# A change to a kernel

A Trainium2 kernel in raw Bass. Each change is traced through the code before it is run; then its result is given, and at the end why.

## The inputs

From the reference program:

~~~python
D_MODEL = 1024
BATCH = 1
SEQ = 1024
DEPTH = 1
DEC_BATCH = 8
DEC_SEQ = 4
PAST_LEN = 4096
PAGE_SIZE = 128
POOL_WINDOWS = (2, 4, 8, 16)
N_POOL_GROUPS = len(POOL_WINDOWS)
POOL_WIDTH = D_MODEL // 2
POOL_GROUP = POOL_WIDTH // N_POOL_GROUPS
POOL_HIST = max(POOL_WINDOWS) - 1
ATTN_GROUPS = ((128, 1), (512, 4), (2048, 16))
N_ATTN_GROUPS = len(ATTN_GROUPS)
HEAD_DIM = 64
HEADS_PER_GROUP = D_MODEL // 256
GROUP_WIDTH = HEADS_PER_GROUP * HEAD_DIM
ROPE_THETA = 10000.0
QB = 128
D_FF = 11 * D_MODEL // 4
CONV_W = 3
RMS_EPS = 1e-6
GATE_OFF = POOL_WIDTH + 3 * N_ATTN_GROUPS * GROUP_WIDTH
IN_WIDTH = GATE_OFF + 2 * D_MODEL
kernel_name = 'hybrid_pool_dilated_attn_convffn_step'
_drawn_inputs = setup_inputs
def setup_inputs(seed: int = 0) -> dict:
    key = jax.random.key(seed)
    ks = iter(jax.random.split(key, 32))
    def nrm(shape, scale):
        return scale * jax.random.normal(next(ks), shape, jnp.float32)
    wb = [min(w, PAST_LEN) for w, _ in ATTN_GROUPS]
    kvs = (DEPTH, DEC_BATCH)
    hd = (HEADS_PER_GROUP, HEAD_DIM)
    return {
        'x_prompt': nrm((BATCH, SEQ, D_MODEL), 1.0),
        'x_sample': nrm((DEC_BATCH, DEC_SEQ, D_MODEL), 1.0),
        'state_pool': nrm((DEPTH, DEC_BATCH, POOL_HIST, POOL_WIDTH), 1.0),
        'cache_k_w128': nrm(kvs + (wb[0],) + hd, 1.0),
        'cache_v_w128': nrm(kvs + (wb[0],) + hd, 1.0),
        'cache_k_w512': nrm(kvs + (wb[1],) + hd, 1.0),
        'cache_v_w512': nrm(kvs + (wb[1],) + hd, 1.0),
        'cache_k_w2048': nrm(kvs + (wb[2],) + hd, 1.0),
        'cache_v_w2048': nrm(kvs + (wb[2],) + hd, 1.0),
        'state_ffn_conv': nrm((DEPTH, DEC_BATCH, CONV_W - 1, 2 * D_FF), 1.0),
        'norm_mix_pre': 1.0 + nrm((DEPTH, D_MODEL), 0.05),
        'norm_mix_post': 1.0 + nrm((DEPTH, D_MODEL), 0.05),
        'norm_ffn_pre': 1.0 + nrm((DEPTH, D_MODEL), 0.05),
        'norm_ffn_post': 1.0 + nrm((DEPTH, D_MODEL), 0.05),
        'w_in': nrm((DEPTH, D_MODEL, IN_WIDTH), D_MODEL ** -0.5),
        'b_gate': nrm((DEPTH, 2 * D_MODEL), 0.1),
        'pool_w': nrm((DEPTH, N_POOL_GROUPS, POOL_GROUP, POOL_GROUP), POOL_GROUP ** -0.5),
        'pool_scale': 1.0 + nrm((DEPTH, POOL_WIDTH), 0.1),
        'w_branch_pool': nrm((DEPTH, POOL_WIDTH, D_MODEL), POOL_WIDTH ** -0.5),
        'w_branch_attn': nrm((DEPTH, GROUP_WIDTH, D_MODEL), GROUP_WIDTH ** -0.5),
        'w_out': nrm((DEPTH, D_MODEL, D_MODEL), D_MODEL ** -0.5),
        'ffn_w_up': nrm((DEPTH, D_MODEL, 2 * D_FF), D_MODEL ** -0.5),
        'ffn_conv_w': nrm((DEPTH, CONV_W, 2 * D_FF), CONV_W ** -0.5),
        'ffn_conv_b': nrm((DEPTH, 2 * D_FF), 0.02),
        'ffn_w_down': nrm((DEPTH, D_FF, D_MODEL), D_FF ** -0.5),
    }
def setup_inputs(seed=0):
    import zlib
    import numpy as np
    out = dict(_drawn_inputs(seed))
    spreads = {}
    factors = {'ffn_conv_b': 3.542}
    for name, (base, spread) in spreads.items():
        noise = np.random.default_rng([zlib.crc32(name.encode()), seed]).standard_normal(out[name].shape)
        drawn = base * np.exp(spread * noise) if base else spread * noise
        out[name] = __import__('jax').numpy.asarray(drawn.astype(out[name].dtype))
    for name, factor in factors.items():
        out[name] = (out[name] * factor).astype(out[name].dtype)
    return out
~~~

## The kernel

This version passes the check below. Parts that the changes do not touch are left out, as marked.

~~~python
from contextlib import ExitStack
import numpy as np
import concourse.bass as bass
from concourse import mybir
F32 = mybir.dt.float32
F32R = mybir.dt.float32r
ALU = mybir.AluOpType
ACT = mybir.ActivationFunctionType
AX_X = mybir.AxisListType.X
P = 128
D = 1024
KC = D // P
# ... lines 13 to 15 left out
T = TP + TS
# ... lines 17 to 27 left out
FC = F // P
FM, DQ = FC // 2, D // 2
# ... lines 30 to 70 left out
def build(nc, io):
    ctx = ExitStack()
    with ctx:
# ... lines 74 to 248 left out
        row_sum = sb("row_sum", [P, 4, DQ])
# ... lines 250 to 253 left out
        cact = [sb("cact0", [P, T])]
# ... lines 255 to 261 left out
        cact.append(sb("cact1", [P, T]))
# ... lines 263 to 271 left out
        def operand(offset, row, at_row):
            width = [P, at_row + 2, row]
            kinds = (("stage", F32), ("hi", F32R), ("lo", F32R))
            return [at(offset + 4 * 2 * row * i)(f"down_{kind}_{offset}", [P, 2, row], dt)[:, :, 0:DQ] for i, (kind, dt) in enumerate(kinds)]
        d_slots = [operand(offset, row, 0) for offset, row in ((Z, T), (Y, T), (HT + 8704, DQ), (HT + 20992, DQ), (TW, DQ), (TW + 24 * DQ, DQ))]
# ... lines 277 to 284 left out
        s_left = at(Z + 4 * HALF)("s_left", [TS, DQ])
# ... lines 286 to 306 left out
        asum = nc.dram_tensor("asum", (FM, P, 4, DQ), F32, kind="Internal").ap()
# ... lines 308 to 350 left out
        const_in = sem("const_in")
# ... lines 352 to 354 left out
        ident_in = sem("ident_in")
# ... lines 356 to 450 left out
        conv_done = [sem(f"conv_done{s}") for s in range(2)]
        gelu_done = sem("gelu_done")
        act_ready = sem("act_ready")
# ... lines 454 to 479 left out
        pair_step, row_step, row_out = par_turned, ident_in, const_in
        PAIR_STEP, ROW_STEP, ROW_OUT = 1, 16, 16 * 8
# ... lines 482 to 493 left out
        def _(sp):
# ... lines 495 to 717 left out
            def load_down(s):
                n, m = divmod(s, FM)
                even, odd = acts[2 * m * P:(2 * m + 1) * P, :], acts[(2 * m + 1) * P:(2 * m + 2) * P, :]
                rows, weights = ((even[:, 0:DQ], w_dn[2 * m][:, 0:DQ]), (odd[:, 0:DQ], w_dn[2 * m + 1][:, 0:DQ]),
                                 (asum[m, :, 1, :], wsum[m, :, 1, DQ:D]), (asum[m, :, 2, :], wsum[m, :, 0, DQ:D]),
                                 (asum[m, :, 0, :], wsum[m, :, 0, 0:DQ]), (asum[m, :, 3, :], w_dn[2 * m + 1][:, DQ:D]),
                                 (odd[:, DQ:TP], wsum[m, :, 1, 0:DQ]))[n]
# ... lines 725 to 728 left out
                elif n == 2:
                    sp.wait_ge(row_out, ROW_OUT + 16 * (m + 1))
# ... lines 731 to 754 left out
            for s in range(NWD, NDOWN):
# ... lines 756 to 761 left out
                if s == 2 * FM:
                    sp.wait_ge(row_step, ROW_STEP + 4 * FM)
# ... lines 764 to 781 left out
        def _(pool):
# ... lines 783 to 852 left out
                pool.wait_ge(sv_in[0], 16 * (b + 1))
                if b >= 1:
                    pool.wait_ge(c_done, b + 1)
                if b >= 2:
                    pool.wait_ge(s_lo, LO0 + b - 1)
                pool.tensor_tensor(acc[:, :, :].rearrange("p t (h d) -> p t h d", d=DH),
                                   vt[0][:, 0:1, :].rearrange("p t (h d) -> p t h d", d=DH).to_broadcast([P, NT, NH, DH]),
                                   weights(0).rearrange("p (t h) -> p t h", h=NH).unsqueeze(3).to_broadcast([P, NT, NH, DH]),
                                   ALU.mult).then_inc(s_pv, 1)
                for g in range(1, NG):
                    pool.wait_ge(sv_in[g], 16 * (b + 1))
                    v = vt[g][:, :, :].rearrange("p t (h d) -> p (t h) d", d=DH)
                    pool.tensor_tensor(v, v, weights(g).unsqueeze(2).to_broadcast([P, NT * NH, DH]), ALU.mult).then_inc(s_mul, 1)
                    pool.wait_ge(s_mul, MUL0 + 2 * b + g)
                    pool.wait_ge(s_pv, NG * (b + 1) + g)
                    pool.tensor_tensor(acc[:, :, :], acc[:, :, :], vt[g][:, :, :], ALU.add).then_inc(s_pv, 1)
            pool.memset(pick[:, :].bitcast(F32), 0.0).then_inc(pool_set, 1)
            pool.wait_ge(pool_set, 2)
            pool.memset(pick[:, NB:NB + 1].bitcast(F32), 1.0).then_inc(pool_set, 1)
            pool.wait_ge(s_oT, 1)
            pool.dma_start(ats, oacc[:, :]).then_inc(ats_out, 16)
            pool.wait_ge(s_pT_out, 1)
            for b in range(NB):
                cached_values(b)
            def sums(f):
                x11, x12, x21, x22 = (tw_stage[a][:, h * HK:(h + 1) * HK, :] for a in range(2) for h in range(2))
                pool.wait_ge(w_lo, f * 7 + (U0 - 1))
                pool.wait_ge(wq_in[1][0], f * 16 + (WQ0[1] + 16))
                pool.wait_ge(wq_in[1][1], f * 16 + (WQ0[1] + 16))
                pool.tensor_tensor(ws_sum[0][:, :, :], x21, x22, ALU.add).then_inc(w_sum, 1)
                pool.wait_ge(wq_in[0][0], f * 16 + (WQ0[0] + 16))
                pool.wait_ge(w_sum, f * 4 + (U0 + 1))
                pool.tensor_tensor(ws_sum[1][:, :, :], ws_sum[0][:, :, :], x11, ALU.subtract).then_inc(w_sum, 1)
                pool.tensor_tensor(ws_sum[2][:, :, :], x11, x21, ALU.subtract).then_inc(w_sum, 1)
                pool.wait_ge(w_lo, f * 7 + U0)
                pool.wait_ge(wq_in[0][1], f * 16 + (WQ0[0] + 16))
                pool.wait_ge(w_sum, f * 4 + (U0 + 2))
                pool.tensor_tensor(ws_sum[3][:, :, :], x12, ws_sum[1][:, :, :], ALU.subtract).then_inc(w_sum, 1)
            def second_half(i):
                n = ORDER[i]
                a, b = max(n * P - HALF, 0), n * P + tile_of(n)[1] - HALF
                pool.wait_ge(t_step, U0 + 2 * HALF_TILES.index(i) + 2)
                pool.tensor_tensor(t_sum[3][:, :, a:b], t_sum[2][:, :, a:b], h1[:, 0:HK, a:b], ALU.subtract)
                pool.tensor_tensor(t_sum[4][:, :, a:b], h1[:, HK:KC, a:b], t_sum[2][:, :, a:b], ALU.subtract).then_inc(t_sums, 1)
            def pair_sums(m):
                b = PAIR_BUF[m]
                w11, w12, w21, w22 = (w_pair[b][:, x, c * DQ:(c + 1) * DQ] for x in range(2) for c in range(2))
                pool.wait_ge(pair_in[b], PAIR_IN[b] + 32 * pairs_in(m))
                pool.tensor_tensor(w11, w12, w11, ALU.subtract).then_inc(pair_step, 1)
                pool.wait_ge(pair_step, PAIR_STEP + 4 * m + 1)
                pool.tensor_tensor(w12, w22, w12, ALU.subtract).then_inc(pair_step, 1)
                pool.wait_ge(pair_step, PAIR_STEP + 4 * m + 2)
                pool.tensor_tensor(w22, w22, w11, ALU.subtract).then_inc(pair_step, 1)
                pool.wait_ge(pair_step, PAIR_STEP + 4 * m + 3)
                pool.tensor_tensor(w21, w22, w21, ALU.subtract).then_inc(pair_step, 1)
                pool.wait_ge(pair_step, PAIR_STEP + 4 * m + 4)
                for x in range(2):
                    pool.dma_start(wsum[m, :, x, :], w_pair[b][:, x, :]).then_inc(pair_out[b], 16)
            for m in range(8):
                pair_sums(m)
            for i, tile in enumerate(HALF_TILES[:3]):
                pair_sums(8 + i)
                second_half(tile)
            pool.wait_ge(x2_out, 16 * 7 + U0)
            pool.wait_ge(hn_ready[1], 7)
            sums(0)
            pool.wait_ge(o_mm, 9 + 2)
            pool.memset(chist[:, :, :], 0.0).then_inc(pool_set, 1)
            cp = io["conv_p"][0, 0].rearrange("i (a f p) -> i f a p", a=2, p=P)
            cs = io["conv_s"][0].rearrange("b i (a f p) -> (b i) f a p", a=2, p=P)
            def store(i, x, more=True):
                f = i * 2 + x
                pool.wait_ge(act_ready, f + 1)
                pool.dma_start(acts[bass.ds(f * P, P), :], cact[x][:, :]).then_inc(act_out[x], 16)
                if more:
                    sums(f + 2)
                pool.wait_ge(cnat_done, f + 1)
                pool.dma_start(cp[:, bass.ds(f, 1)].rearrange("r o a p -> r (o a) p"), cnat[0:2, :, :]).then_inc(cnat_out, 16)
                pool.dma_start(cs[:, bass.ds(f, 1)].rearrange("r o a p -> r (o a) p"), cnat[2:2 + 2 * NB, :, :])\
                    .then_inc(cnat_out, 16)
# ... lines 933 to 946 stand in the diff
                for x in range(2):
                    store(i, x)
                row_sums(i)
            for x in range(2):
                store(FC // 2 - 1, x, False)
            row_sums(FC // 2 - 1)
        @block.tensor
        def _(pe):
            def credit(s, n):
                pe.nop().then_inc(s, n)
            for s in ht_turned:
                credit(s, 2)
            credit(s_pv, 3)
            credit(o_mm, 2)
            def turn_tile(u, tiles, n, s, bank):
                pe.wait_ge(hn_ready[u], n + 1)
                pe.wait_ge(ht_done[u], n + 1)
                for c in range(KC):
                    last = pe.transpose(PS[:, bank + c // 4, (c % 4) * P:(c % 4 + 1) * P],
                                        tiles[s][:, c * P:(c + 1) * P], ident[:, :])
                last.then_inc(ht_turned[u], 1)
            def sample_rows(bank, w_hi, w_lo, width, k):
                passes = (((2 * TS, smp[k // HK][:, k % HK, :], w_hi), (TS, smp[k // HK][:, k % HK, 0:TS], w_lo)))
                for i, (rows, x, w) in enumerate(passes if k < KC - 1 else passes[::-1]):
                    last = pe.matmul(PS[0:rows, bank, 0:width], x, w[:, k, :], start=(k == 0 and i == 0), stop=(k == KC - 1 and i == 1))
                return last
            def v_slot(g, n):
                bank = n % 2
                if n >= 2:
                    pe.wait_ge(v_ready, g * NU + n - 1)
                else:
                    need(pe, rope_done, g * NTILE - 1 + n)
                if g == 0:
                    pe.wait_ge(ht_done[0], n + 1 + 2)
                for k in range(KC):
                    if n == 0:
                        pe.wait_ge(qw_lo, g * 16 + k + 1)
                    if n == NU:
                        last = sample_rows(bank, wv_hi, wv_lo, GW, k)
                        continue
                    for i, (x, w) in enumerate(((hT_hi, wv_hi), (hT_hi, wv_lo), (hT_lo, wv_hi))):
                        last = pe.matmul(PS[:, bank, 0:GW], tokens(x, 0, n, k), w[:, k, :],
                                         start=(k == 0 and i == 0), stop=(k == KC - 1 and i == 2))
                last.then_inc(v_done, 1)
            def qk_slot(g, j):
                bank = (j + 1) % 2
                if j >= 2:
                    pe.wait_ge(rope_done, g * NTILE + j - 1)
                else:
                    pe.wait_ge(v_ready, g * NU + 8)
                    if j:
                        pe.wait_ge(s_step, 2 * g + 2)
                for k in range(KC):
                    if j == 0:
                        pe.wait_ge(qw_lo, g * 16 + 8 + k + 1)
                        last = sample_rows(bank, wqk_hi, wqk_lo, 2 * GW, k)
                        continue
                    for i, (x, w) in enumerate(((hT_hi, wqk_hi), (hT_hi, wqk_lo), (hT_lo, wqk_hi))):
                        last = pe.matmul(PS[:, bank, :], tokens(x, g, j - 1, k), w[:, k, :],
                                         start=(k == 0 and i == 0), stop=(k == KC - 1 and i == 2))
                last.then_inc(qk_done, 1)
            def turn_unit(g, u):
                n = g * NU + u
                pe.wait_ge(rope_done, g * NTILE + u + 2)
                need(pe, a_qkT, n)
                bank = 6 if g == 2 else 2
                if (g, u) == (2, 0):
                    pe.wait_ge(a_pT_hi, 2 * NU)
                for c in range(4):
                    last = pe.transpose(PS[:, bank, c * P:(c + 1) * P], zr[(u + 1) % 3][:, c * P:(c + 1) * P], ident[:, :])
                last.then_inc(a_turned, 1)
            def blocks_of(g, u):
                return [((u - 1) % 3, 0)] * has_prev(g, u) + [(u % 3, 1)]
            def score_unit(g, u):
                n = g * NU + u
                pe.wait_ge(a_qkT, n + 1)
                need(pe, a_max, n)
                for h in range(NH):
                    c, hh = divmod(h, 2)
                    half = slice(hh * DH, hh * DH + DH)
# ... lines 1027 to 1086 left out
            def channels(pair, s, kc, x_hi, x_lo, free, copied, between=None, first=None):
                bank = 3 * s if first is None else first
                pe.wait_ge(tw_lo_done, pair * 2 + (s + 1 + 2))
# ... lines 1090 to 1357 left out
        def _(act):
# ... lines 1359 to 1446 left out
            def split_tw(pair, s, kc):
                act.wait_ge(tw_in[s], pair * 16 + 16)
                act.wait_ge(tp_done[s], pair)
# ... lines 1450 to 1671 left out
            def conv_start(f, a):
                act.wait_ge(cedge, f + 1)
                act.wait_ge(c_out, f * 7 + (U0 + 7 - a))
                if a:
                    act.wait_ge(act_ready, f)
# ... lines 1677 to 1684 left out
            def gelu(f):
                act.wait_ge(conv_done[0], f + 1)
                act.wait_ge(act_ready, f)
# ... lines 1688 to 1752 left out
        def _(dve):
# ... lines 1754 to 1891 left out
            def low_tw(pair, s, kc):
                dve.wait_ge(tw_hi_done, pair * 2 + (s + 1))
# ... lines 1894 to 2159 left out
                    summed(0, 0, 2, 2)
                    summed(0, 0, 3, 3)
                renorm(i)
                if i:
                    out_turned(i - 1)
                if i == 7:
                    quarter(0, 0, 0, 0, 0)
                    quarter(0, 0, 0, 1, 1)
                    low_t(1, 2, 0)
                    low_t(2, 1, 0)
                    low_t(3, 3, 0)
            quarter(0, 0, 1, 1, 4)
            summed(0, 0, 1, 5)
            out_turned(8)
            second_half(7)
            second_half(8)
            dve.wait_ge(pool_set, 4)
            for a in range(2):
                dve.memset(cext[a][:, 0:2], 0.0)
            def samples(x, width):
                return x.rearrange("p (b t) -> p b t", t=width)
            def low_down(s):
                dve.wait_ge(wd_hi_done, s + 1)
                dve.tensor_tensor(d_lo[s % NWD], d_stage[s % NWD], d_hi[s % NWD].bitcast(F32), ALU.subtract).then_inc(wd_lo_done, 1)
            def low_samples(part):
                parts = ((0, FM - 1, FM), (1, 0, FM)) if part else ((0, 0, FM - 1),)
                for x, a, b in parts:
                    dve.tensor_tensor(s_both[:, x, a:b, TS:2 * TS], s_stage[:, x, a:b, :], s_both[:, x, a:b, 0:TS].bitcast(F32), ALU.subtract)
            def c11(f):
                dve.wait_ge(p_done, f * 7 + (U0 + 2))
                dve.wait_ge(u_out, f + (U0 + 1))
                dve.tensor_tensor(cext[0][:, 2:2 + HALF].rearrange("p (b t) -> p b t", b=2), PS[:, 0:2, 0:BH], p1[:, :, :],
                                  ALU.add).then_inc(c_out, 1)
            def with_p6(f):
                dve.wait_ge(p_done, f * 7 + (U0 + 3))
                dve.tensor_tensor(u2[:, :, :], PS[:, 4:6, 0:BH], p1[:, :, :], ALU.add).then_inc(c_out, 1)
            def with_p7(f):
                dve.wait_ge(p_done, f * 7 + (U0 + 4))
                dve.wait_ge(c_out, f * 7 + (U0 + 2))
                dve.tensor_tensor(u3[:, :, :], PS[:, 2:4, 0:BH], u2[:, :, :], ALU.add).then_inc(c_out, 1)
            def c21(f):
                dve.wait_ge(p_done, f * 7 + (U0 + 5))
                dve.wait_ge(c_out, f * 7 + (U0 + 3))
                dve.tensor_tensor(cext[1][:, 2:2 + HALF].rearrange("p (b t) -> p b t", b=2), PS[:, 0:2, 0:BH], u3[:, :, :],
                                  ALU.add).then_inc(c_out, 1)
            def right_half(a, bank, other, u):
                dve.tensor_tensor(cext[a][:, 2 + HALF:2 + HALF + BH], PS[:, bank, 0:BH], u[:, 0, :], ALU.add)
                dve.tensor_tensor(cext[a][:, 2 + HALF + BH:2 + TP], PS[:, other, 0:BH - TS], u[:, 1, 0:BH - TS], ALU.add)
                return dve.tensor_tensor(samples(cext[a][:, 2 + TP:CW_], 6)[:, :, 2:6], samples(PS[:, other, BH - TS:BH], NT),
                                         samples(u[:, 1, BH - TS:BH], NT), ALU.add)
            def c22(f, first=False):
                dve.wait_ge(p_done, f * 7 + (U0 + 6))
                if first:
                    dve.tensor_tensor(u2[:, 0, :], PS[:, 7, 0:BH], u2[:, 0, :], ALU.add)
                    dve.tensor_tensor(u2[:, 1, :], PS[:, 5, 0:BH], u2[:, 1, :], ALU.add).then_inc(c_out, 1)
                else:
                    dve.tensor_tensor(u2[:, :, :], PS[:, 4:6, 0:BH], u2[:, :, :], ALU.add).then_inc(c_out, 1)
                dve.wait_ge(ctail_done, f * 2)
                right_half(1, 7 if first else 4, 5, u3).then_inc(c_out, 1)
            def c12(f):
                dve.wait_ge(p_done, f * 7 + (U0 + 7))
                dve.wait_ge(c_out, f * 7 + (U0 + 5))
                right_half(0, 0, 1, u2).then_inc(c_out, 1)
            def edges(f):
                dve.wait_ge(chist_t, f + 1)
                for x in range(2):
                    edge = dve.tensor_copy(samples(cext[x][:, 2 + TP:CW_], 6)[:, :, 0:2],
                                           PS[:, 6, x * P:x * P + 2 * NB].rearrange("p (b t) -> p b t", t=2))
                edge.then_inc(cedge, 1)
            def near(f, a):
                dve.wait_ge(conv0[a], f + 1)
                dve.scalar_tensor_tensor(cacc[a][:, 2:CW_], cext[a][:, 1:CW_ - 1], taps[1][:, bass.ds(f + a * FC, 1)],
                                         cacc[a][:, 2:CW_], ALU.mult, ALU.add).then_inc(conv_step, 1)
            def far(f, a):
                dve.wait_ge(conv_step, f * 2 + (2 - a))
                dve.scalar_tensor_tensor(cacc[a][:, 2:CW_], cext[a][:, 0:CW_ - 2], taps[0][:, bass.ds(f + a * FC, 1)],
                                         cacc[a][:, 2:CW_], ALU.mult, ALU.add).then_inc(conv_done[a], 1)
            def gated_up(i, x):
                f = i * 2 + x
                dve.wait_ge(gelu_done, f + 1)
# ... lines 2240 to 2249 stand in the diff
                    c12(f - 1)
                    summed(f, r, 3, 3)
                    far(f - 1, 1)
                if first:
                    dve.wait_ge(t_sums, TS0 + 5)
                    low_t(5, 2, 1)
                    low_t(6, 3, 1)
                    c11(f)
                    low_t(4, 4, 0)
                    low_t(7, 4, 1)
                    with_p6(f)
                    low_t(8, 1, 1)
                    summed(f, r, 4, 6)
                    low_weights(7, 3, tw_stage[0][:, 0:HK, :])
                    edges(f)
                else:
                    quarter(f, r, 1, 1, 4)
                    near(f - 1, 0)
                    far(f - 1, 0)
                    summed(f, r, 1, 5)
                    dve.wait_ge(conv_done[0], f)
                    c11(f)
                    dve.wait_ge(conv_done[1], f)
                    edges(f)
                    with_p6(f)
                    summed(f, r, 4, 6)
                    gated_up(*pair)
                with_p7(f)
                if not last and not first:
                    low_weights(f * 7 + 7, (7 * r + 7) % 4, tw_stage[0][:, 0:HK, :])
                c21(f)
                if not last:
                    low_weights(f * 7 + 8, (7 * r + 8) % 4, tw_stage[0][:, HK:KC, :])
                else:
                    low_down(0)
# ... lines 2285 to 2290 stand in the diff
                for r in range(1, 5):
                    up(i * 4 + r, r % 4, pair=(i * 2 + (r - 1) // 2, (r - 1) % 2))
            up(FC - 1, (FC - 1) % 4, last=True, pair=(FC // 2 - 1, 0))
            low_down(1)
            c12(FC - 1)
            near(FC - 1, 1)
            low_down(2)
            far(FC - 1, 1)
            near(FC - 1, 0)
            dve.wait_ge(wd_hi_done, 4)
            low_samples(0)
            low_down(3)
# ... lines 2303 to 2308 stand in the diff
                c11, v, u3, c22 = left(t)
                ps = PS[:, bank_of(n, t), :]
                if n < 6 and t == 3:
                    dve.wait_ge(wd_used, (n + 1) * FM)
                else:
                    dve.wait_ge(f_mm, 3 * n + t + 1)
                if n == 0 and t == 0:
                    dve.wait_ge(row_step, ROW_STEP + 4 * FM)
                    for x in range(2):
                        dve.wait_ge(act_out[x], ACT_OUT + 16 * FM)
                if n:
                    dve.wait_ge(f_free, 4 * (n - 1) + t + 1)
                if n == 0:
                    last = dve.tensor_copy(v, ps)
                elif n == 1:
                    last = dve.tensor_tensor(c11, ps, v, ALU.add)
                elif n == 3:
                    last = dve.tensor_tensor(u3, ps, v, ALU.add)
                elif n == 6:
                    last = dve.tensor_tensor(u3, u3, ps, ALU.subtract)
                else:
                    if n == 4:
                        dve.tensor_tensor(c22, ps, u3, ALU.add)
                    last = dve.tensor_tensor(v, ps, v, ALU.add)
                last.then_inc(f_free, 1)
            s_steps = [U0 + 10]
            def s_part(ins):
                ins.then_inc(t_step, 1)
                s_steps[0] += 1
                dve.wait_ge(t_step, s_steps[0])
            def evict_samples(i):
                dst = (s_left[:, :], fsum[:, 0:DQ], fsum[:, DQ:D])[i]
                dve.wait_ge(wd_used, (1, 2, 6)[i] * FM)
                s_part(dve.tensor_copy(dst, PS[TS:2 * TS, 7, :]))
                s_part(dve.tensor_tensor(dst, PS[0:TS, 7, :], dst, ALU.add))
                dve.nop().then_inc(s_evac, 1)
                if i:
                    s_part(dve.tensor_tensor(dst, dst, s_left[:, :], ALU.add))
            f_steps = [0]
            def final_rows(i):
                n = DOWN_ORDER[i]
                rows = tile_of(n)[1]
                y = fsum[:, :] if n == 8 else y_tile[n][:, :]
                dve.wait_ge(o_ss, 9 + i + 1)
                if i == 0:
                    dve.wait_ge(gain_in, 64)
                dve.tensor_tensor(y, y, gfin[0:rows, :], ALU.mult).then_inc(f_step, 1)
                dve.wait_ge(o_rms, 9 + i + 1)
                dve.reciprocal(prstd[0:rows, 1, n:n + 1], prms[0:rows, 1, n:n + 1]).then_inc(f_step, 1)
                dve.wait_ge(f_step, 2 * i + 2)
                if n % 4 == 0:
                    dve.wait_ge(x_in[n // 4], 16 * (4 if n == 0 else 3))
                dve.scalar_tensor_tensor(y, y, prstd[0:rows, 1, n:n + 1], xnat[0:rows, n, :], ALU.mult, ALU.add).then_inc(y_ready, 1)
            for s in range(5, NDOWN):
                if s == FM - 1:
                    dve.wait_ge(wd_hi_done, s + 1)
                    low_samples(1)
                low_down(s)
                if s % FM == 3 and s > FM:
                    n = s // FM - 1
                    for t in range(4):
                        evict(n, t)
                    if n in (0, 1, 5):
                        evict_samples(min(n, 2))
                if s in (NDOWN - 8, NDOWN - 7, NDOWN - 5):
                    final_rows({NDOWN - 8: 0, NDOWN - 7: 1, NDOWN - 5: 2}[s])
            final_rows(3)
            final_rows(4)
            for t in range(4):
                evict(6, t)
                final_rows(5 + t)
_OUT = [("y_prompt", (1, TP, D)), ("y_sample", (NB, NT, D)), ("pool_p", (1, 1, HIST, PW)), ("pool_s", (1, NB, HIST, PW))]
for _w, _ in WINDOWS:
    for _n in "kv":
        _OUT += [(f"{_n}{_w}_p", (1, 1, min(_w, TP), NH, DH)), (f"{_n}{_w}_s", (1, NB, _w, NH, DH))]
_OUT += [("conv_p", (1, 1, 2, 2 * F)), ("conv_s", (1, NB, 2, 2 * F))]
def kernel(**inputs):
    import concourse.bacc as bacc
    from concourse.bass_utils import run_bass_kernel_spmd
    nc = bacc.Bacc("TRN2", target_bir_lowering=False, num_devices=1)
# ... lines 2389 to 2395 left out
~~~

## The check

Each version is built for the chip and then run in the instruction-level simulator with its race detector on. The run must end, and the outputs must be finite and agree with the reference within bounds. A version can fail by a data race, a semaphore race, a deadlock, NaN or inf, wrong values, a read of memory that it has not written, or a refusal by the build. The simulator fills memory that was never written with NaN and refuses most reads of bytes that still belong to an earlier tile.

## Change 1, to the kernel above

~~~diff
--- before.py
+++ after.py
@@ -933,14 +933,6 @@
             pool.wait_ge(t_lo_done, U0 + 7)
             sums(1)
             def row_sums(i):
-                a11, a21, a12, a22 = (cact[x][:, c * DQ:(c + 1) * DQ] for x in range(2) for c in range(2))
-                pool.wait_ge(row_out, i * 16 + ROW_OUT)
-                pool.tensor_tensor(row_sum[:, 0, :], a21, a22, ALU.add).then_inc(row_step, 1)
-                pool.tensor_tensor(row_sum[:, 2, :], a11, a21, ALU.subtract).then_inc(row_step, 1)
-                pool.wait_ge(row_step, i * 4 + (ROW_STEP + 1))
-                pool.tensor_tensor(row_sum[:, 1, :], row_sum[:, 0, :], a11, ALU.subtract).then_inc(row_step, 1)
-                pool.wait_ge(row_step, i * 4 + (ROW_STEP + 3))
-                pool.tensor_tensor(row_sum[:, 3, :], a12, row_sum[:, 1, :], ALU.subtract).then_inc(row_step, 1)
                 pool.wait_ge(row_step, i * 4 + (ROW_STEP + 4))
                 pool.dma_start(asum[bass.ds(i, 1)].rearrange("o p q c -> (o p) q c"), row_sum[:, :, :]).then_inc(row_out, 16)
             with pool.Fori(0, FC // 2 - 1) as i:
@@ -2240,10 +2232,18 @@
                 dve.wait_ge(conv_done[1], f + 1)
                 need = i * 16 + ACT_OUT
                 dve.wait_ge(act_out[x], need)
-                dve.wait_ge(row_step, i * 4 + ROW_STEP)
                 dve.tensor_tensor(cact[x][:, 0:TP], cgel[:, 2:2 + TP], cacc[1][:, 2:2 + TP], ALU.mult)
                 dve.tensor_tensor(samples(cact[x][:, TP:T], NT), samples(cgel[:, 2 + TP:CW_], 6)[:, :, 2:6],
                                   samples(cacc[1][:, 2 + TP:CW_], 6)[:, :, 2:6], ALU.mult).then_inc(act_ready, 1)
+            def row_sums(i):
+                a11, a21, a12, a22 = (cact[x][:, c * DQ:(c + 1) * DQ] for x in range(2) for c in range(2))
+                dve.wait_ge(row_out, i * 16 + ROW_OUT)
+                dve.tensor_tensor(row_sum[:, 0, :], a21, a22, ALU.add).then_inc(row_step, 1)
+                dve.tensor_tensor(row_sum[:, 2, :], a11, a21, ALU.subtract).then_inc(row_step, 1)
+                dve.wait_ge(row_step, i * 4 + (ROW_STEP + 1))
+                dve.tensor_tensor(row_sum[:, 1, :], row_sum[:, 0, :], a11, ALU.subtract).then_inc(row_step, 1)
+                dve.wait_ge(row_step, i * 4 + (ROW_STEP + 3))
+                dve.tensor_tensor(row_sum[:, 3, :], a12, row_sum[:, 1, :], ALU.subtract).then_inc(row_step, 1)
             def up(f, r, first=False, last=False, pair=None):
                 if not first:
                     near(f - 1, 1)
@@ -2285,6 +2285,8 @@
                 c22(f, first)
                 if not last:
                     low_weights(f * 7 + 9, (7 * r + 9) % 4, ws_sum[1][:, :, :])
+                if pair and pair[1]:
+                    row_sums(pair[0])
             up(0, 0, first=True)
             dve.wait_ge(x2_out, 16 * NTILE + U0)
             with dve.Fori(0, (FC - 2) // 4) as i:
@@ -2303,6 +2305,8 @@
             far(FC - 1, 0)
             gated_up(FC // 2 - 1, 1)
             low_down(4)
+            dve.wait_ge(conv_done[0], FC)
+            row_sums(FC // 2 - 1)
             def left(t):
                 return y_tile[t][:, 0:DQ], y_tile[t][:, DQ:D], y_tile[4 + t][:, 0:DQ], y_tile[4 + t][:, DQ:D]
             def evict(n, t):
~~~

### Trace

1. The diff, in order.
 - Pool `row_sums(i)`: the `row_out` wait and four `tensor_tensor` into `row_sum` go. The wait on `row_step` at `i * 4 + (ROW_STEP + 4)` and the DMA to `asum[i]` stay.
 - Vector `gated_up`: `dve.wait_ge(row_step, i * 4 + ROW_STEP)` goes.
 - Vector `row_sums(i)` is new: it reads `cact[0]` and `cact[1]`, writes `row_sum`, waits on `row_out`, and increments and waits on `row_step`.
 - `up`: `row_sums(pair[0])` after `c22` when `pair[1]` is 1.
 - Tail: `dve.wait_ge(conv_done[0], FC)` and `row_sums(FC // 2 - 1)` after `low_down(4)`.

2. Counts. FC = 22 and FM = 11. The loop runs `(FC - 2) // 4` = 5 trips with r = 1..4. At i = 0, r = 2 gives pair (0, 1) and r = 4 gives (1, 1). The middle trip i = 2 gives (4, 1) and (5, 1). The last trip gives (8, 1) and (9, 1). `up(FC - 1, ..., pair=(FC // 2 - 1, 0))` adds none, and the tail adds pair 10. That is 11 calls and 44 increments, so `ROW_STEP + 4 * FM` is met for SP and for `evict`.

3. Does Pool's DMA still wait for its data? Pool waits for `i * 4 + ROW_STEP + 4`: 20 for i = 0, 60 for i = 10. The fourth Vector operation carries that increment, and the other three come earlier on the same in-order engine. The DMA read is ordered.

4. Is rewriting `row_sum` ordered against the previous DMA? `dve.wait_ge(row_out, i * 16 + ROW_OUT)` asks 128 for i = 0, 144 for i = 1 and 288 for i = 10, each the full 16 of DMA i - 1. That closes the reuse. `row_sum[:, 1, :]` is made after `ROW_STEP + 1`, when element 0 is written, and element 3 waits for `+ 3`, when element 1 is written.

5. Is there a cycle between the queues? Vector at pair i waits for Pool's DMA i - 1. Pool gets there after `store(i - 1, 1)`, which calls `sums(2i + 1)` and wants `w_lo` at `(2i + 1) * 7 + U0`. Vector is at the end of `up(2i + 2)` by then, or for pair 10 in the tail, and has issued those `low_weights`. The printed waits form no cycle; SP's weight-load lines are left out.

6. Does the dropped wait in `gated_up` leave `cact` overwritten while sums still read it? The readers are now on Vector. For pair (1, 0), in `up(3)`, `gated_up` waits for `conv_done[1]` at 3. `far(2, 1)` in `up(3)` gives that increment, and it follows `row_sums(0)` of `up(2)` on the same queue. The Trainium skill states that the Vector queue is strict FIFO. An increment from an operation after `row_sums(0)` therefore covers its reads. `act_out[x]` still covers the stores to DRAM. This closes.

7. In the loop, do the sums see finished `cact`? `a22` is `cact[1][:, DQ:2 * DQ]`, columns 512 to 1023, written by the first operation of `gated_up(i, 1)`, `cact[x][:, 0:TP]`. No wait on `act_ready` appears in Vector's `row_sums`, and the Trainium skill warns that neither program order nor the DRAIN makes a same-engine read after write safe. So some later wait must cover it. After `gated_up(*pair)` comes `with_p7(f)`, whose wait `f * 7 + (U0 + 2)` is met by `with_p6`, before `gated_up`, and covers nothing here. Next `c21(f)` waits for `f * 7 + (U0 + 3)`. The increments per f are c11, with_p6, with_p7, c21, c22 twice and c12, so value 3 is with_p7, issued after `gated_up`. Once that wait passes, both writes of `gated_up` are done. `row_sums(pair[0])` comes after `c21` and `c22`. In the loop it closes.

8. Does the same hold in the tail? The order there is:
 - `far(FC - 1, 0)`, whose `.then_inc(conv_done[a], 1)` raises `conv_done[0]` to 22;
 - `gated_up(FC // 2 - 1, 1)`, writing `cact[1]` and raising `act_ready` to 22;
 - `low_down(4)`, with `dve.wait_ge(wd_hi_done, s + 1)`, that is 5;
 - `dve.wait_ge(conv_done[0], FC)`, that is 22;
 - `row_sums(10)`, with `row_out` at 288.
 `conv_done[0]` is incremented once per f by `far(f, 0)`, so 22 comes from an operation before `gated_up`. It says nothing of the writes to `cact[1]`.

9. Can another wait between them cover the write? `row_out` at 288 is DMA 9, sent when `row_step` showed pair 9's sums; Pool needs no `act_ready` of 22 for it. `wd_hi_done` at 5 counts the high parts of down operands. Operand 4 has m = 4, rows of f = 8 and 9, which need only stores long past. Its loading and ScalarE lines are left out, but the printed `conv_start` and `gelu` wait for `act_ready` at f, at most 21, which is `gated_up(10, 0)`. No wait on `act_ready` at 22 stands on any printed path into `wd_hi_done`. `low_down(4)`'s own increment, `wd_lo_done`, would cover `gated_up`, but Vector does not wait on it there.

10. Which accesses clash? The first operation, `row_sum[:, 0, :] = a21 + a22`, reads `cact[1]` columns 512 to 1023. The write is the multiply into `cact[1][:, 0:1024]`, two Vector operations earlier (the samples multiply and `low_down(4)`), with no wait on either a semaphore it raises or one raised later. Could the operations between serve instead? On silicon one intervening Vector operation removed the stale read in the skill's measurement, so real data may come out right. That is a timing observation and not a semaphore edge, and a race detector that follows semaphores sees none. The second operation reads only `cact[0]`: `a11` and `a21`. It was written by `gated_up(10, 0)` in `up(FC - 1)`, covered by `c21(FC - 1)`. The fourth operation reads `a12` in `cact[1]`, but after waits on `row_step` that cover the write. The fault is confined to the first read.

11. Legality: all operands are F32 SBUF tensors that Pool read and wrote with the same shapes, and the Vector engine takes two SBUF inputs starting at partition 0. No space is added. `row_step` is `ident_in`, already at 16 from its DMA before transposes fed Vector, so its increments do not mix.

12. Weighing: loop sums, reuse of `cact` and `row_sum`, and counts all close. The remaining fault is the tail's wait on `conv_done[0]`, met before the `gated_up` it should follow. It holds on every schedule, since no printed edge orders write and read. The forecast is a data race on `cact[1]` between Vector's last `gated_up` and `row_sums(10)`; the residual doubt is the hidden chain into `wd_hi_done` and the intervening operations.

Verdict before the run: it fails with a data race (chance of passing: 14 in 100).

### Result

The version failed with a data race.

~~~text
RaceCondition: Single-core race (core 0)
READ(cact1_223) without proper synchronization with prior op WRITE(cact1_223) which is DVE instruction #1419, but this READ is only synchronized with DVE instructions through #1418.
Prior Instruction I-12898 : DVE TensorTensor wait:S[act_out1]>=224 out=[dt.float32@cact1_223_set:[[1056, 128], [1, 1024]]] in=[dt.float32@cgel_227_set+2:[[1074, 128], [1, 1024]], dt.float32@cacc1_226_set+2:[[1074, 128], [1, 1024]]] op=AluOpType.mult 
Current Instruction I-12904 : DVE TensorTensor wait:S[const_in]>=288 out=[dt.float32@row_sum_208_set:[[2048, 128], [1, 512]]] in=[dt.float32@cact0_213_set+512:[[1056, 128], [1, 512]], dt.float32@cact1_223_set+512:[[1056, 128], [1, 512]]] op=AluOpType.add  update:S[ident_in]++1
~~~

## Trying a fix

Steps 8 to 10 found this fault. I-12904 waits for `const_in`, which is `row_out`, at 288, so it is `row_sums(10)`; I-12898 is the wide multiply of `gated_up(10, 1)`, #1419. The repair must wait for an increment after #1419: `act_ready` at FC.

~~~diff
--- before.py
+++ after.py
@@ -2306,5 +2306,5 @@
             gated_up(FC // 2 - 1, 1)
             low_down(4)
-            dve.wait_ge(conv_done[0], FC)
+            dve.wait_ge(act_ready, FC)
             row_sums(FC // 2 - 1)
             def left(t):
~~~

`act_ready` rises once per `gated_up`, 22 times in all, and Pool's `store` already counts it as f + 1 without an offset. The last rise is on the multiply right after #1419, so the wait covers both writes to `cact[1]`. That increment needs nothing later from Vector, so no new cycle arises. The risk left is a second race that the first one hid, in the loop's sums or in left-out lines; it looks small. Chance of passing: 91 in 100.

The patched version passed the check.

The run confirms that a wait on `act_ready` at 22 gives the first sum its edge to the last `gated_up`, and no second race showed; the patched version was not run on a chip. The patch cures the fault. It keeps the sums on Vector and replaces the one wait in the tail, behind `low_down(4)`, by one that the last `gated_up` meets. The wait could instead stand inside `row_sums`, at `i * 2 + 2`, which would guard the loop's calls too.

## Why change 1 failed

The rule is in the message and in the Trainium skill's Vector page: program order does not make a same-engine read after write safe. Before the change Pool's sums stood behind `pool.wait_ge(act_ready, f + 1)` in `store`, which now guards only the store. Whether a chip would be harmed is unclear: the same page says that one intervening Vector operation removed the stale read, and two stand between here.

The trace in hindsight. The forecast was right, and steps 8 to 10 decided it. The message names the write and the read that step 10 gave. It also settles the doubt over `wd_hi_done` and `row_out`: neither gave an edge covering the write. Step 9 rested partly on left-out loading and ScalarE lines. Step 7's claim that `c21` covers the loop is borne out by the patched version's pass, since its loop calls of `row_sums` still have no `act_ready` wait of their own. One detail of step 9 is false: for s = 4, `divmod(s, FM)` gives n = 0 and m = 4, and `load_down` then takes `even[:, 0:DQ]`, so operand 4 has the rows of f = 8 alone and not of f = 9; the conclusion does not depend on it. Two smaller slips change nothing either: in step 4 the 128 that pair 0 waits for is the starting value `ROW_OUT`, since no DMA i - 1 to `asum` exists there, and in step 10 the wide multiply is three Vector operations before the read, with the two named ones between them.

To carry over. When work moves from a consumer engine onto the engine that produces its input, check that the semaphore wait the consumer had is replaced by an explicit drain or by a wait, new or already there, that leads back, directly or through another engine's wait, to an increment carried by the last write or by a later compute instruction of that engine, for every call site, the tail included.
